# A change to a kernel

A Trainium2 kernel in Tile. Each change is traced through the code before it is run; then its result is given, and at the end why.

## The inputs

From the reference program:

~~~python
D_MODEL = 1024
BATCH = 1
SEQ = 256
DEPTH = 2
DEC_BATCH = 8
DEC_SEQ = 16
PAST_LEN = 128
CHUNK = 64
Q_BLOCK = 128
N_EVEN = (DEPTH + 1) // 2
N_ODD = DEPTH // 2
EPS = 1e-5
ROPE_THETA = 10000.0
N_MOD = 9
D_FF = ((8 * D_MODEL // 3 + 127) // 128) * 128
A_HEAD_DIM = 64
A_HEADS = D_MODEL // (4 * A_HEAD_DIM)
A_V_DIM = 2 * A_HEAD_DIM
A_SCALE = A_HEAD_DIM ** -0.5
MLA_HEADS = D_MODEL // 256
MLA_NOPE = 128
MLA_ROPE = 64
MLA_V = 128
MLA_Q_RANK = 3 * D_MODEL // 8
MLA_KV_RANK = D_MODEL // 4
MLA_SCALE = (MLA_NOPE + MLA_ROPE) ** -0.5
AB_IN = 2 * A_HEADS * 2 * A_HEAD_DIM + A_HEADS * A_V_DIM + MLA_Q_RANK + MLA_KV_RANK + MLA_ROPE
AB_OUT = A_HEADS * A_V_DIM + MLA_HEADS * MLA_V
C_HEAD_DIM = 64
C_HEADS = D_MODEL // C_HEAD_DIM
C_SCALE = C_HEAD_DIM ** -0.5
C_PAST_CHUNKS = 8
C_BAND_PAST = C_PAST_CHUNKS * CHUNK
C_BAND = C_BAND_PAST + CHUNK
REL_CLIP = 128
kernel_name = 'hybrid_streaming_encoder_step'
~~~

The reference program's inputs, by name, type and shape:

~~~text
x_prompt: float32 [1, 256, 1024]
x_sample: float32 [8, 16, 1024]
cache_a_k: float32 [1, 8, 128, 4, 2, 64]
cache_a_v: float32 [1, 8, 128, 4, 128]
cache_mla_latent: float32 [1, 8, 128, 256]
cache_mla_krope: float32 [1, 8, 128, 64]
cache_c_k: float32 [1, 8, 128, 16, 64]
cache_c_v: float32 [1, 8, 128, 16, 64]
c_prompt: float32 [1, 1024]
c_sample: float32 [8, 1024]
ada_w: float32 [2, 1024, 9216]
ada_b: float32 [2, 9216]
norm_g: float32 [2, 3, 1024]
ffn_w_in: float32 [2, 2, 1024, 5632]
ffn_w_out: float32 [2, 2, 2816, 1024]
ab_w_in: float32 [1, 1024, 2240]
a_lambda: float32 [1, 4, 64]
a_subln_g: float32 [1, 128]
mla_q_norm_g: float32 [1, 384]
mla_w_uq: float32 [1, 384, 768]
mla_kv_norm_g: float32 [1, 256]
mla_w_ukv: float32 [1, 256, 1024]
ab_w_out: float32 [1, 1024, 1024]
c_w_in: float32 [1, 1024, 3072]
c_rel_bias: float32 [1, 16, 257]
c_w_out: float32 [1, 1024, 1024]
final_norm_g: float32 [1024]
~~~

## The kernel

This version passes the check below. Parts that the changes do not touch are left out, as marked.

~~~python
import math
from contextlib import ExitStack
import concourse.bass as bass
import concourse.tile as tile
from concourse import mybir
from concourse._compat import with_exitstack
F32 = mybir.dt.float32
F32R = mybir.dt.float32r
BF16 = mybir.dt.bfloat16
AF = mybir.ActivationFunctionType
ALU = mybir.AluOpType
AX = mybir.AxisListType
PSUM = bass.MemoryType.PSUM
DRAM = bass.MemoryType.DRAM
D = 1024
KD = 8
NP = 256
NS = 8
LS = 16
NT = 384
# ... lines 21 to 23 left out
LK = PAST + LS
# ... lines 25 to 32 left out
class Weave:
    def __init__(self, width, ahead=1):
        self.width, self.ahead = width, ahead
        self.queue, self.live, self.done = [], [], set()
        self.turn = 0
        self.left = 0
    def add(self, make, stages, tag=None, need=(), load=None):
        self.queue.append([make, stages, tag, need, load])
        self.left += stages
# ... lines 42 to 55 left out
    def step(self, n=1):
        for _ in range(n):
# ... lines 58 to 86 left out
def kernel_body(
    ctx: ExitStack, tc: tile.TileContext,
    x_prompt, x_sample, cache_a_k, cache_a_v, cache_mla_latent, cache_mla_krope,
    cache_c_k, cache_c_v, c_prompt, c_sample, ada_w, ada_b, norm_g, ffn_w_in, ffn_w_out,
    ab_w_in, a_lambda, a_subln_g, mla_q_norm_g, mla_w_uq, mla_kv_norm_g, mla_w_ukv,
    ab_w_out, c_w_in, c_rel_bias, c_w_out, final_norm_g,
    ident_in, rope_in, pat_in,
    y_p, y_s, a_k_p, a_k_s, a_v_p, a_v_s, lat_p, lat_s, kr_p, kr_s, c_k_p, c_k_s, c_v_p, c_v_s,
):
# ... lines 96 to 109 left out
    cst = ctx.enter_context(tc.tile_pool(name="cst", bufs=1))
    hpool = ctx.enter_context(tc.tile_pool(name="hpool", bufs=1))
    rawp = ctx.enter_context(tc.tile_pool(name="rawp", bufs=4))
    unitp = ctx.enter_context(tc.tile_pool(name="unitp", bufs=3))
    adap = ctx.enter_context(tc.tile_pool(name="adap", bufs=4))
    tmp = ctx.enter_context(tc.tile_pool(name="tmp", bufs=2))
    small = ctx.enter_context(tc.tile_pool(name="small", bufs=6))
    psum = ctx.enter_context(tc.tile_pool(name="psum", bufs=8, space=PSUM))
    N_UNITS, N_ADA, N_EXTRA = 3, 4, 4
    PR, SA = slice(0, NP), slice(NP, NT)
    BANKS = {"d": 4, "b": 3, "ada": 1}
    def bank(tag="b"):
        return psum.tile([128, 512], F32, tag=tag, name="bank", bufs=BANKS[tag])
    def seqs(ap):
        return ap.rearrange("p (s j) -> p s j", j=LS)
    ident = cst.tile([128, 128], F32, name="ident")
    act.dma_start(out=ident, in_=ident_in)
    ones = cst.tile([128, 128], F32, name="ones")
    dve.memset(ones, 1.0)
    epst = cst.tile([128, 1], F32, name="epst")
    dve.memset(epst, EPS)
    scT = cst.tile([128, KD, 32], F32, name="scT")
    dve.memset(scT, 0.0)
    adabT = cst.tile([128, 2, 72], F32, name="adabT")
    ngT = cst.tile([128, 56], F32, name="ngT")
    xT = [cst.tile([128, NT], F32, name=f"xT{d}") for d in range(KD)]
    modT = [cst.tile([128, 72, 9], F32, name=f"modT{l}") for l in range(2)]
    def behind(later, first):
        later, first = (getattr(i, "ins", i) for i in (later, first))
        tc.add_manual_dep(later, first.name, mybir.DependencyInfo(mybir.DependencyClass.NoSync, mybir.DependencyReason.DATA), reason="order")
    class Stream:
# ... lines 141 to 147 stand in the diff
            self.units.append(view)
        def dma(self):
            view = self.units[self.nd]
            t = rawp.tile(list(view.shape), F32, tag="raw", name="raw")
            sp.dma_start(out=t, in_=view)
            self.tiles.append(t)
            self.nd += 1
        def split(self):
            src = self.tiles.pop(0)
            h = unitp.tile(src.shape, F32R, tag="wh", name="wh")
            lo = unitp.tile(src.shape, F32R, tag="wl", name="wl")
            parts = act.copy(out=h, in_=src), dve.tensor_tensor(out=lo, in0=src, in1=h.bitcast(F32), op=ALU.subtract)
            if self.after:
                for later, first in zip(parts, self.after):
                    behind(later, first)
                self.after = None
            self.parts[self.ns] = (h, lo)
            self.ns += 1
            while len(self.tiles) < self.depth and self.nd < len(self.units):
                self.dma()
        def ahead(self, held=0):
            while self.ns < min(self.nu - held + N_UNITS, len(self.units)):
                self.split()
        def next(self, held=0):
            self.ahead(held)
            u = self.parts.pop(self.nu)
            self.nu += 1
            return u
    stream = Stream()
    def krows(w):
        return w.rearrange("(k p) f -> p k f", p=128)
    def add_cols(w, c0):
        for k0 in (0, 4):
            stream.add(krows(w)[:, k0:k0 + 4, c0:c0 + 256])
    EARLY = 3
    K_ROWS = ((0, 4), (4, 4), (8, 4), (12, 4), (16, 3), (19, 3))
# ... lines 184 to 192 stand in the diff
        for p in range(3):
            for k0, nk in K_ROWS:
                stream.add(w[:, k0:k0 + nk, p * 256:(p + 1) * 256])
        for d in (6, 7):
            for k0, nk in ((0, 8), (8, 8), (16, 6)):
                stream.add(w[:, k0:k0 + nk, d * 128:(d + 1) * 128])
        if final:
            for k0, nk in K_ROWS:
                stream.add(w[:, k0:k0 + nk, 768:1024])
    def add_tok(w, c0, n):
        for k0 in range(0, KD, 2):
            stream.add(krows(w)[:, k0:k0 + 2, c0:c0 + n])
    def add_out(w, parts):
        for ks in parts:
            for c0 in (0, 512):
                for k0 in ks:
                    stream.add(krows(w)[:, k0:k0 + 2, c0:c0 + 512])
    AB_PARTS = ((4,), (6,), (0, 2))
    C_PARTS = ((0, 2), (4, 6))
    add_ffn(0, 0, EARLY)
    for c0, n in ((1920, 320), (1536, 384), (0, 512), (512, 512), (1024, 512)):
        add_tok(ab_w_in[0], c0, n)
# ... lines 215 to 217 left out
    for t in range(4):
        for part in range(3):
            add_cols(c_w_in[0], part * D + t * 256)
# ... lines 221 to 223 left out
        (wh, wl), (xh, xl) = w, x
# ... lines 225 to 228 left out
    ADA_STEPS, ADA_BATCH = KD + 3, 4
    class Ada:
        def __init__(self):
            self.loads = [(l, m, k) for l, m in ADA for k in range(KD)]
            self.n = 0
            self.tiles = []
# ... lines 235 to 238 left out
        def load(self, pl=None, tag=None):
            l, m, k = self.loads[self.n]
            t = (pl or adap).tile([128, D], F32, tag=tag or "ada", name="ada")
            sp.dma_start(out=t, in_=ada_w[l][k * 128:(k + 1) * 128, m * D:(m + 1) * D])
            self.tiles.append((t, pl))
            self.n += 1
        def ahead(self):
            while self.n < len(self.loads):
                pl = self.extra if self.n // KD <= self.last and self.n % 2 else None
                if sum(p is pl for _, p in self.tiles) >= (N_EXTRA if pl else self.cap):
                    return
                self.load(pl)
        def run(self):
            for l, m in ADA:
                ps = None
                for k in range(KD):
                    self.due.append(k)
                    if len(self.due) >= min(ADA_BATCH, len(self.tiles)) or k == KD - 1 or self.now:
                        ps = ps or bank("ada")
                        for kk in self.due:
                            t, _ = self.tiles.pop(0)
                            for g in range(4):
                                pe.matmul(out=ps[32 * g:32 * g + 32, 0:256], lhsT=scT[:, kk, :], rhs=t[:, g * 256:(g + 1) * 256],
                                          start=(kk == 0), stop=(kk == KD - 1), tile_position=(0, 32 * g))
# ... lines 263 to 265 left out
                mrow = tmp.tile([128, 256], F32, tag="mrow", name="mrow", bufs=1)
                act.copy(out=mrow, in_=ps[:, 0:256])
                yield
                pt = ps[:, 256:512]
                for b in range(2):
                    pe.transpose(out=pt[:, b * 128:(b + 1) * 128], in_=mrow[:, b * 128:(b + 1) * 128], identity=ident)
                yield
                bias = adabT[:, l, m * 8:m * 8 + 8]
                for b in range(2):
                    dve.tensor_tensor(out=modT[l][:, m * 8:m * 8 + 8, :].rearrange("p (g b) s -> p b g s", b=2)[:, b],
                                      in0=pt[:, b * 128:(b + 1) * 128].rearrange("p (g s) -> p g s", s=32)[:, :, 0:9],
                                      in1=bias.rearrange("p (g b) -> p b g", b=2)[:, b].unsqueeze(2).to_broadcast([128, 4, 9]), op=ALU.add)
                self.finish(l, m, 0, KD)
                yield
        def finish(self, l, m, d, n):
            rows = modT[l][:, m * 8 + d:m * 8 + d + n, :]
            if m in (1, 4, 7):
                c = (l * 3 + m // 3) * 8 + d
                dve.tensor_scalar(out=rows, in0=rows, scalar1=1.0, scalar2=None, op0=ALU.add)
                dve.tensor_tensor(out=rows, in0=rows, in1=ngT[:, c:c + n].unsqueeze(2).to_broadcast([128, n, 9]), op=ALU.mult)
            if m in (2, 8):
                dve.tensor_scalar(out=rows, in0=rows, scalar1=0.5, scalar2=None, op0=ALU.mult)
# ... lines 288 to 294 stand in the diff
        def half(self, m, half, tiles):
            ps = bank("ada")
            for k in range(KD):
                for g in range(4):
                    pe.matmul(out=ps[32 * g:32 * g + 32, 0:128], lhsT=scT[:, k, :], rhs=tiles[k // 2][:, k % 2, g * 128:(g + 1) * 128],
# ... lines 300 to 305 stand in the diff
            dve.tensor_tensor(out=modT[0][:, c:c + 4, :], in0=pt.rearrange("p (g s) -> p g s", s=32)[:, :, 0:9],
                              in1=adabT[:, 0, c:c + 4].unsqueeze(2).to_broadcast([128, 4, 9]), op=ALU.add)
            self.finish(0, m, half * 4, 4)
        def step(self, n=1):
            for _ in range(n):
                if self.pos >= self.limit:
                    return
                next(self.it)
                self.pos += 1
        def blocks(self, n):
            n = min(n, KD - self.pos % ADA_STEPS)
            self.now = True
            for _ in range(n):
                self.step()
            self.now = False
        def upto(self, l, m):
            self.limit = ADA_STEPS * (ADA.index((l, m)) + 1)
        def until(self, l, m):
            end = ADA_STEPS * (ADA.index((l, m)) + 1)
            self.limit = max(self.limit, end)
            self.step(end - self.pos)
    ada = Ada()
    def rstd_of(ss, n, dim):
        std = small.tile([128, n], F32, tag="std", name="std")
        act.activation(out=std, in_=ss, func=AF.Sqrt, scale=1.0 / dim, bias=epst)
        rs = small.tile([128, n], F32, tag="rstd", name="rstd")
        dve.reciprocal(out=rs, in_=std)
        return rs
    def warm(x):
        act.activation(out=small.tile([128, 1], F32, tag="warm", name="warm"), in_=x[:, NT - 1:NT], func=AF.Sqrt, scale=0.0, bias=epst)
    hT = [[None] * KD, [None] * KD]
    def new_h(d):
        for i in range(2):
            hT[i][d] = hpool.tile([128, NT], F32R, tag=f"h{i}{d}", name=f"h{i}{d}")
    class Norm:
        def __init__(self, l, j):
            self.mod = modT[l] if l is not None else None
# ... lines 343 to 345 left out
            self.xs = {}
        def full(self, d):
            sq = tmp.tile([128, NT], F32, tag="sq", name="sq", bufs=3)
            act.activation(out=sq, in_=xT[d], func=AF.Square)
# ... lines 350 to 354 left out
            self.scale_s(d)
        def tail(self, d):
            sq = tmp.tile([128, NT], F32, tag="sq", name="sq", bufs=3)
            for tok in (PR, SA):
                act.activation(out=sq[:, tok], in_=xT[d][:, tok], func=AF.Square)
            self.late.append(sq)
        def scale_s(self, d):
            if self.mod is not None:
                g1 = self.mod[:, (self.m0 + 1) * 8 + d, 1:9].unsqueeze(2).to_broadcast([128, NS, LS])
                self.xs[d] = tmp.tile([128, 128], F32, tag=f"xs{d}", name="xs", bufs=1)
                dve.tensor_tensor(out=seqs(self.xs[d]), in0=seqs(xT[d][:, SA]), in1=g1, op=ALU.mult)
        def sums(self, blocks):
            ps = bank()
            parts = [self.acc] + self.late
            for i, b in enumerate(blocks):
                for k, sq in enumerate(parts):
                    pe.matmul(out=ps[:, i:i + 1], lhsT=sq[:, b * 128:(b + 1) * 128], rhs=ones[:, 0:1], start=(k == 0), stop=(k == len(parts) - 1))
            return rstd_of(ps[:, 0:len(blocks)], len(blocks), D)
        def sum_part(self, ps, sq, first=False):
            for b in range(3):
                pe.matmul(out=ps[:, b:b + 1], lhsT=sq[:, b * 128:(b + 1) * 128], rhs=ones[:, 0:1], start=first and b == 0, stop=True, skip_group_check=True)
        def spread(self, rs):
            self.bc = bank()
            for b in range(3):
                pe.matmul(out=self.bc[:, b * 128:(b + 1) * 128], lhsT=rs[:, b:b + 1].to_broadcast([128, 128]), rhs=ident, start=True, stop=True)
            self.bs = tmp.tile([128, 128], F32, tag="bs", name="bs", bufs=1)
            act.copy(out=self.bs, in_=self.bc[:, SA])
        def h(self, ds=range(KD)):
            made = []
            for d in ds:
                new_h(d)
                made.append(self.h_prompt(d, self.bc))
                self.h_sample(d, self.bs)
            return made
        def h_prompt(self, d, bc):
            g1 = self.mod[:, (self.m0 + 1) * 8 + d, 0:1]
            sh = self.mod[:, self.m0 * 8 + d, 0:1]
            u = tmp.tile([128, NP], F32, tag="up", name="up", bufs=2)
            dve.scalar_tensor_tensor(out=u, in0=bc[:, 0:NP], scalar=g1, in1=xT[d][:, PR], op0=ALU.mult, op1=ALU.mult)
            h, lo = hT[0][d][:, PR], hT[1][d][:, PR]
            return (act.activation(out=h, in_=u, func=AF.Identity, bias=sh, scale=1.0),
                    dve.scalar_tensor_tensor(out=lo, in0=u, scalar=sh, in1=h.bitcast(F32), op0=ALU.add, op1=ALU.subtract))
        def h_sample(self, d, bs):
            sh = self.mod[:, self.m0 * 8 + d, 1:9].unsqueeze(2).to_broadcast([128, NS, LS])
            u = tmp.tile([128, 128], F32, tag="us", name="us", bufs=4)
            pool.tensor_tensor(out=u, in0=self.xs[d], in1=bs, op=ALU.mult)
            dve.tensor_tensor(out=seqs(u), in0=seqs(u), in1=sh, op=ALU.add)
            h, lo = hT[0][d][:, SA], hT[1][d][:, SA]
            act.copy(out=h, in_=u)
            pool.tensor_tensor(out=lo, in0=u, in1=h.bitcast(F32), op=ALU.subtract)
        def fill(self):
            pass
    def gate_p(l, mod, d, y):
        x = xT[d][:, PR]
        dve.scalar_tensor_tensor(out=x, in0=y[:, PR], scalar=modT[l][:, mod * 8 + d, 0:1], in1=x, op0=ALU.mult, op1=ALU.add)
    def gate_s(l, mod, d, y):
        x = xT[d][:, SA]
        g = modT[l][:, mod * 8 + d, 1:9].unsqueeze(2).to_broadcast([128, NS, LS])
        t = tmp.tile([128, 128], F32, tag="gt", name="gt")
        dve.tensor_tensor(out=seqs(t), in0=seqs(y[:, SA]), in1=g, op=ALU.mult)
        dve.tensor_tensor(out=x, in0=t, in1=x, op=ALU.add)
    def close(l, mod, ds, ys, norm, hold=3):
        for d, y in zip(ds, ys):
            gate_p(l, mod, d, y)
            gate_s(l, mod, d, y)
            norm.tail(d)
        ada.upto(*norm.filled)
        n = len(ada.tiles)
        with tc.manual_schedule(engines={mybir.EngineType.PE}):
            ps = bank()
            norm.sum_part(ps, norm.acc, True)
            ada.blocks((3 * n + 4) // 8)
            for sq in norm.late:
                norm.sum_part(ps, sq)
            ada.blocks((2 * n + 4) // 8)
            norm.spread(rstd_of(ps[:, 0:3], 3, D))
            ada.blocks(n // 4)
        for d in ds:
            norm.scale_s(d)
        stream.after = norm.h()[hold]
        ada.step(ADA_STEPS - KD)
    def feature_part(banks, k0, slot=None):
        w = stream.next()
        n = w[0].shape[1]
        for kk in range(n):
            k = k0 + kk
            for mi in range(2):
                ms, out = slice(mi * 128, (mi + 1) * 128), banks[mi][:, 0:NT]
                pe.matmul(out=out, lhsT=w[0][:, kk, ms], rhs=hT[0][k], start=(k == 0), stop=False)
                pe.matmul(out=out, lhsT=w[1][:, kk, ms], rhs=hT[0][k], start=False, stop=False)
            if slot and (n == 2 or kk % 2):
                slot()
        for kk in range(n):
            k = k0 + kk
            for mi in range(2):
                pe.matmul(out=banks[mi][:, 0:NT], lhsT=w[0][:, kk, mi * 128:(mi + 1) * 128], rhs=hT[1][k], start=False, stop=(k == KD - 1))
    def feature_group(slot=None):
        banks = [bank("d"), bank("d")]
        for k0 in (0, 4):
            feature_part(banks, k0, slot)
        return banks
    def first_groups():
        groups = [[bank("d"), bank("d")], [bank("d"), bank("d")], [bank(), bank()]]
        for k0 in (0, 4):
            for banks in groups:
                feature_part(banks, k0)
        return groups
    def ffn(l, i, gate_mod, nxt, closing=None, early=(), side=iter(())):
        with ExitStack() as es:
            fp = es.enter_context(tc.tile_pool(name="ffn", bufs=1))
            ft = es.enter_context(tc.tile_pool(name="fft", bufs=2))
            if closing is None:
                ada.extra, ada.last = es.enter_context(tc.tile_pool(name="ffx", bufs=N_EXTRA)), ADA.index(nxt.filled)
            ah = [fp.tile([128, NT], F32R, name=f"ah{k}") for k in range(KF)]
            al = [fp.tile([128, NT], F32R, name=f"al{k}") for k in range(KF)]
            early = list(early or first_groups())
            for p in range(11):
                if p >= 2:
                    next(side, None)
                g = early.pop(0) if early else feature_group()
                s = []
                for mi in range(2):
                    s.append(ft.tile([128, NT], F32, tag="s", name="s"))
                    act.activation(out=s[mi], in_=g[mi][:, 0:NT], func=AF.Silu)
                ada.step()
                u = early.pop(0) if early else feature_group()
                for mi in range(2):
                    k = 2 * p + mi
                    a = ft.tile([128, NT], F32, tag="a", name="a")
                    dve.tensor_tensor(out=a, in0=s[mi], in1=u[mi][:, 0:NT], op=ALU.mult)
                    act.copy(out=ah[k], in_=a)
                    dve.tensor_tensor(out=al[k], in0=a, in1=ah[k].bitcast(F32), op=ALU.subtract)
# ... lines 487 to 489 left out
            for p in range(3):
                y = [bank("d"), bank("d")]
                k0 = 0
                while k0 < KF:
                    w = stream.next()
# ... lines 495 to 510 left out
            for d in (6, 7):
                y = bank("d")
                k0 = 0
                for _ in range(3):
                    w = stream.next()
# ... lines 516 to 523 left out
                if d == 6:
# ... lines 525 to 528 left out
                    warm(xT[6])
            close(l, gate_mod, [7], [y], nxt, 1 if (l, i) == (0, 0) else 3)
            ada.extra = None
    def out_product(y, c, ks, units):
        n = len(ks)
        for i in range(n):
            for j in range(2):
                k, w = ks[i] + j, units[i]
                prod3(y[:, 0:NT], [t[:, j, c:c + 128] for t in w], (hT[0][k], hT[1][k]), i == 0 and j == 0, j == 1 and i == n - 1)
    def out_half(l, ks, d0, mod, slot, done=None, left=None):
        units = [stream.next(i) for i in range(len(ks))]
# ... lines 540 to 555 left out
    def last_out(l, ks, mod, nxt):
# ... lines 557 to 559 left out
        warm(xT[3])
# ... lines 561 to 563 left out
    def split_h(d, src):
        new_h(d)
        act.copy(out=hT[0][d], in_=src)
        dve.tensor_tensor(out=hT[1][d], in0=src, in1=hT[0][d].bitcast(F32), op=ALU.subtract)
    def token_chunk(n, weave, slots):
        ps = [bank("d") for _ in range(3)]
        for ui in range(4):
            w = stream.next()
            for kk in range(2):
                k = 2 * ui + kk
                for b in range(3):
                    bs = slice(b * 128, (b + 1) * 128)
                    prod3(ps[b][:, 0:n], (hT[0][k][:, bs], hT[1][k][:, bs]), [t[:, kk, :] for t in w], k == 0, k == KD - 1)
# ... lines 577 to 580 left out
    def token_cols(slot):
        ps = [bank("d") for _ in range(3)]
        for half in range(2):
            w = stream.next()
            for kk in range(4):
                k = 4 * half + kk
                for b in range(3):
                    bs = slice(b * 128, (b + 1) * 128)
                    prod3(ps[b][:, 0:256], (hT[0][k][:, bs], hT[1][k][:, bs]), [t[:, kk, :] for t in w], k == 0, k == KD - 1)
# ... lines 590 to 594 left out
    def transposes(ps, blocks):
        for i, (src, m) in enumerate(blocks):
            pe.transpose(out=ps[0:m, i * 128:(i + 1) * 128], in_=src, identity=ident)
    QB = ((0, 128), (128, 384))
    PARTS = ((0, 128, 0, 0, 128, True), (128, 256, 128, 0, 128, False), (256, 384, 128, 128, 256, True))
    def soft_rows(S, regions, scale, P, n_rows=128):
        n = len(regions)
        nb = small.tile([n_rows, n], F32, tag="nb", name="nb")
        sm = small.tile([n_rows, n], F32, tag="sm", name="sm")
        for i, (a, b) in enumerate(regions):
            dve.tensor_reduce(out=nb[:, i:i + 1], in_=S[:, a:b], axis=AX.X, op=ALU.max, negate=True)
        if scale != 1.0:
            dve.tensor_scalar(out=nb, in0=nb, scalar1=scale, scalar2=None, op0=ALU.mult)
        for i, (a, b) in enumerate(regions):
            act.activation(out=P[:, a:b], in_=S[:, a:b], func=AF.Exp, bias=nb[:, i:i + 1], scale=scale, accum_out=sm[:, i:i + 1])
        ri = small.tile([n_rows, n], F32, tag="ri", name="ri")
        dve.reciprocal(out=ri, in_=sm)
        return ri
    def scale_rows(P, ri):
        for i, (a, b) in enumerate(QB):
            dve.tensor_scalar(out=P[:, a:b], in0=P[:, a:b], scalar1=ri[:, i:i + 1], scalar2=None, op0=ALU.mult)
    def pt_prompt(P, pl):
        ps = bank()
        transposes(ps, [(P[:, i * 128:(i + 1) * 128], 128) for i in range(3)])
        pt = pl.tile([128, NT], F32, tag="pt", name="pt")
        act.copy(out=pt, in_=ps[:, 0:NT])
        return pt
    def pv_prompt(out, pt, v):
        ps = bank()
# ... lines 624 to 627 left out
    def ab_mixer(nxt):
        with ExitStack() as es:
            one = es.enter_context(tc.tile_pool(name="ab1", bufs=1))
# ... lines 631 to 779 left out
                cl = adap.tile([128, 2, 320], F32, tag="ada", name="cl")
# ... lines 781 to 783 left out
            def b_sample(s2):
# ... lines 785 to 789 left out
                for i in range(2):
# ... lines 791 to 794 left out
                    c0 = NP + (2 * s2 + i) * LS
# ... lines 796 to 892 left out
            def a_sample(s2, hf, kv):
                aqb, akT, av = at["aqb"], at["akT"], at["av"]
                c0 = NP + 2 * s2 * LS
# ... lines 896 to 899 left out
                act.copy(out=kt[:, :, :, 0:128], in_=ps.rearrange("p (i r q) -> p i r q", i=2, r=2))
# ... lines 901 to 909 left out
                dve.tensor_scalar(out=cb, in0=cmb, scalar1=ri, scalar2=None, op0=ALU.mult)
                for i in range(2):
                    c = (2 * s2 + i) * LS
                    act.copy(out=pna[64 * i:64 * i + 64, s2, c:c + LS], in_=P[64 * i:64 * i + 64, 128:LK])
# ... lines 914 to 917 left out
                act.copy(out=pt, in_=ps[:, 0:256].rearrange("p (a q) -> p a q", a=2))
# ... lines 919 to 931 left out
                dve.tensor_copy(out=orawa[:, 2 * hf:2 * hf + 2, c0:c0 + 2 * LS].rearrange("p h (i q) -> p h i q", i=2),
                                in_=ps[:, 0:64].rearrange("p (i h q) -> p h i q", i=2, h=2))
                yield
            def a_norm(hf):
                ps = bank()
                for h in range(2):
                    sq = tmp.tile([128, NT], F32, tag="sq", name="sq", bufs=3)
                    act.activation(out=sq, in_=orawa[:, 2 * hf + h, :], func=AF.Square)
                    for b in range(3):
                        c = 3 * h + b
                        pe.matmul(out=ps[:, c:c + 1], lhsT=sq[:, b * 128:(b + 1) * 128], rhs=ones[:, 0:1], start=True, stop=True)
                rs = rstd_of(ps[:, 0:6], 6, 128)
                yield
                for h in range(2):
                    bc = bank()
                    for b in range(3):
                        c = 3 * h + b
                        pe.matmul(out=bc[:, b * 128:(b + 1) * 128], lhsT=rs[:, c:c + 1].to_broadcast([128, 128]), rhs=ident, start=True, stop=True)
                    o = twoa.tile([128, NT], F32, tag="on", name="on")
                    dve.scalar_tensor_tensor(out=o, in0=orawa[:, 2 * hf + h, :], scalar=g08, in1=bc[:, 0:NT], op0=ALU.mult, op1=ALU.mult)
# ... lines 952 to 956 left out
            ss = small.tile([128, 3], F32, tag="ssl", name="ssl")
            for b in range(3):
                sq = tmp.tile([128, NT], F32, tag="sq", name="sq", bufs=3)
                act.activation(out=sq[:, 0:256], in_=ps[b][:, 0:256], func=AF.Square, accum_out=ss[:, b:b + 1])
            rl = rstd_of(ss, 3, 256)
            for b in range(3):
                lat = lat2 if b == 2 else twob.tile([128, 256], F32, tag="tok", name="lat")
                krt = twob.tile([128, 64], F32, tag="krt", name="krt")
                dve.scalar_tensor_tensor(out=lat, in0=ps[b][:, 0:256], scalar=rl[:, b:b + 1], in1=kvg, op0=ALU.mult, op1=ALU.mult)
                rows_out(lat, lat_p, lat_s, b)
                roped(krt.unsqueeze(1), ps[b][:, 256:320].unsqueeze(1), b, 1)
# ... lines 968 to 973 left out
            ss = small.tile([128, 3], F32, tag="ssl", name="ssl")
            for b in range(3):
                sq = tmp.tile([128, NT], F32, tag="sq", name="sq", bufs=3)
                act.activation(out=sq, in_=ps[b][:, 0:NT], func=AF.Square, accum_out=ss[:, b:b + 1])
            rl = rstd_of(ss, 3, 384)
            for b in range(3):
                cqn = twob.tile([128, 384], F32, tag="tok", name="cqn")
                dve.scalar_tensor_tensor(out=cqn, in0=ps[b][:, 0:NT], scalar=rl[:, b:b + 1], in1=qg, op0=ALU.mult, op1=ALU.mult)
# ... lines 982 to 994 left out
            for s2 in range(4):
                weave.add(lambda s2=s2: b_sample(s2), 6, f"bs{s2}", ("ql", "bp0", "bp1", "bp2", "bp3"))
            weave.until(*cqt)
            at["aqT"] = None
            for ci, (gen, name) in enumerate(((aq_gen, "aq"), (ak_gen, "ak"))):
                ps = token_chunk(512, weave, 24 - 8 * ci)
                if ci == 0:
                    weave.until(*bqn_t, *bqr_t, "ql")
                    at["aqT"] = one.tile([128, 4, NP], F32, tag="cqT", name="aqT")
                    at["aqb"] = one.tile([128, 4, NS, 32], F32, tag="wukT", name="aqb")
# ... lines 1005 to 1020 left out
            for b in range(3):
                (act.copy if b != 1 else dve.tensor_copy)(out=av[:, b, :], in_=ps[b])
                rows_out(av[:, b, :], a_v_p, a_v_s, b)
            weave.add(b_up, 4, "bu", [f"bs{i}" for i in range(4)])
# ... lines 1025 to 1050 left out
    def toeplitz():
        e = tmp.tile([128, 384], F32, tag="sq", name="e", bufs=3)[0:16]
        sp.dma_start(out=e[:, 127:384], in_=c_rel_bias[0])
        dve.tensor_copy(out=e[:, 0:127], in_=e[:, 127:128].to_broadcast([16, 127]))
        yield
        rows = toep.rearrange("(q h j) -> h q j", q=128, h=16)
        for q in range(0, 128, 32):
            sp.dma_start(out=rows[:, q:q + 32, :], in_=e.unsqueeze(1).to_broadcast([16, 32, 384]))
# ... lines 1059 to 1062 left out
    def c_mixer(nxt):
        with ExitStack() as es:
            one = es.enter_context(tc.tile_pool(name="c1", bufs=1))
            two = es.enter_context(tc.tile_pool(name="c2", bufs=2))
            weave = Weave(WC)
            oraw = one.tile([128, KD, NT], F32, name="oraw")
            cqb = one.tile([128, KD, NS, 32], F32, name="cqb")
            pn = one.tile([128, 4, 128], F32, name="pn")
            bs = one.tile([128, 4, LK], F32, name="bs")
            for i in range(2):
                for h in range(4):
                    r = 64 * i + 16 * h
                    sp.dma_start(out=bs[r:r + 16, :, :], in_=toep_ap(127 + h * 384, [[16 * 384 - 1, 16], [4 * 384, 4], [1, LK]]))
            def tok_out(src, dst_p, dst_s, b, cols):
                sp.dma_start(out=dst_p[b * 128:(b + 1) * 128, cols] if b < 2 else dst_s[:, PAST - LS:PAST, cols], in_=src)
            def k_gen(ckT, b, tok):
                ps = bank()
                transposes(ps, [(tok[:, i * 128:(i + 1) * 128], 128) for i in range(2)])
                act.copy(out=ckT[:, :, b * 128:(b + 1) * 128], in_=ps[:, 0:256].rearrange("p (h q) -> p h q", h=2))
# ... lines 1082 to 1087 left out
            def c_prompt(qT, ckT, cv, pr, bt):
# ... lines 1089 to 1105 left out
                for hp in range(2):
# ... lines 1107 to 1109 left out
                    act.copy(out=pt, in_=ps[:, 0:NT])
# ... lines 1111 to 1113 left out
                for a, blk, c0, st, sp_ in ((0, 0, 0, True, True), (128, 0, 128, True, False), (128, 1, 256, False, True)):
                    for hp in range(2):
                        r = slice(64 * hp, 64 * hp + 64)
                        c = (2 * lp + hp) * 64
                        pe.matmul(out=ps[r, a:a + 128], lhsT=cv[:, blk, c:c + 64], rhs=pts[hp][:, c0:c0 + 128], start=st, stop=sp_, tile_position=(0, 64 * hp))
                dve.tensor_copy(out=oraw[:, pr, PR], in_=ps[:, 0:256])
# ... lines 1120 to 1126 left out
            def c_sample(ckT, cv, s2, t, kv):
                cols = slice(t * 256, (t + 1) * 256)
                c0 = NP + 2 * s2 * LS
                kt = two.tile([128, 2, 2, LK], F32, tag="kts", name="kts", bufs=NSC)
                pool.tensor_copy(out=kt[:, :, :, 128:LK], in_=ckT[:, :, c0:c0 + 2 * LS].rearrange("p r (i j) -> p i r j", i=2))
                ps = bank()
                transposes(ps, [(kv[:, 0, i, r * 128:(r + 1) * 128], 128) for i in range(2) for r in range(2)])
                act.copy(out=kt[:, :, :, 0:128], in_=ps.rearrange("p (i r q) -> p i r q", i=2, r=2))
# ... lines 1135 to 1140 left out
                dve.tensor_tensor(out=S[:, 0:LK], in0=S[:, 0:LK], in1=bs[:, t, :], op=ALU.add)
                P = two.tile([128, LK], F32, tag="Ps", name="Ps", bufs=NSC)
                ri = soft_rows(S, ((0, LK),), 1.0, P)
                for i in range(2):
                    c = (2 * s2 + i) * LS
                    act.copy(out=pn[64 * i:64 * i + 64, s2, c:c + LS], in_=P[64 * i:64 * i + 64, 128:LK])
# ... lines 1147 to 1150 left out
                act.copy(out=pt, in_=ps[:, 0:256].rearrange("p (a q) -> p a q", a=2))
# ... lines 1152 to 1160 left out
                dve.tensor_scalar(out=o, in0=ps[:, 0:128], scalar1=ri, scalar2=None, op0=ALU.mult)
                for j, dst in enumerate((c_k_s, c_v_s)):
                    sp.dma_start(out=dst[2 * s2:2 * s2 + 2, 0:PAST - LS, cols].rearrange("s l c -> l s c"), in_=kv[LS:PAST, j])
                yield
                ps = bank()
                pe.transpose(out=ps[:, 0:128], in_=o, identity=ident)
                v = ps[:, 0:128].rearrange("p (i r h j) -> p r i h j", i=2, r=2, h=2)
                for hp in range(2):
                    r = slice(64 * hp, 64 * hp + 64)
                    (act.copy if hp else dve.tensor_copy)(out=oraw[r, 2 * t:2 * t + 2, c0:c0 + 2 * LS].rearrange("p r (i j) -> p r i j", i=2), in_=v[r, :, :, hp, :])
                yield
            for t in range(4):
# ... lines 1173 to 1180 left out
                qT = two.tile([128, 2, NP], F32, tag="qT", name="qT")
                for mi in range(2):
                    act.activation(out=qT[:, mi, :], in_=ps[mi][:, PR], func=AF.Copy, scale=C_SCALE)
                    for hp in range(2):
                        r = slice(64 * hp, 64 * hp + 64)
                        dve.tensor_scalar(out=cqb[r, 2 * t + mi, :, 16 * hp:16 * hp + 16], in0=seqs(ps[mi][r, SA]), scalar1=C_SCALE, scalar2=None, op0=ALU.mult)
# ... lines 1187 to 1189 left out
                for b in range(3):
                    tok = two.tile([128, 256], F32, tag="tok", name="tok", bufs=4)
                    (act.copy if b != 1 else dve.tensor_copy)(out=tok, in_=ps[b][:, 0:256])
# ... lines 1193 to 1199 left out
                for b in range(3):
                    (act.copy if b != 1 else dve.tensor_copy)(out=cv[:, b, :], in_=ps[b][:, 0:256])
# ... lines 1202 to 1206 left out
                    for s2 in (2 * i, 2 * i + 1):
                        weave.add(lambda got, s2=s2, t=t, ckT=ckT, cv=cv: c_sample(ckT, cv, s2, t, got), 5, f"cs{s2}{t}", load=lambda s2=s2, t=t: s_load(s2, t))
            weave.until(*[f"cp{i}" for i in range(4)], *[f"cs{s}{t}" for s in range(4) for t in range(2)])
            for h in range(4):
                split_h(h, oraw[:, h, :])
            ada.until(1, 5)
            out_part(1, C_PARTS[0], 5, weave.over(8))
            weave.drain(lambda: ada.step())
            for h in range(4, 8):
                split_h(h, oraw[:, h, :])
            last_out(1, C_PARTS[1], 5, nxt)
    norms = {}
    for l in range(2):
        for j in range(3):
            norms[l, j] = Norm(l, j)
            norms[l, j].first, norms[l, j].wants, norms[l, j].filled = (l, 3 * j + 1), (l, 3 * j), (l, 3 * j + 2)
    with tc.tile_pool(name="start", bufs=1) as st:
        crow = st.tile([9, D], F32, name="crow")
# ... lines 1225 to 1285 stand in the diff
    ada.upto(0, 6)
    ada.cap = 2
    ab_mixer(norms[0, 2])
    ada.cap = N_ADA
    ada.upto(1, 0)
    ffn(0, 1, 8, norms[1, 0], side=toeplitz())
    ada.upto(1, 3)
    ffn(1, 0, 2, norms[1, 1])
    ada.upto(1, 6)
    c_mixer(norms[1, 2])
    fin = ctx.enter_context(tc.tile_pool(name="fin", bufs=1))
    ytok = fin.tile([128, 3, D], F32, name="ytok")
    def gained(d, i):
        tok, n = (PR, SA)[i], (2, 1)[i]
        xg = fin.tile([128, n * 128], F32, tag=f"xg{i}", name="xg", bufs=2)
        (dve if d == KD - 1 else pool).tensor_scalar(out=xg, in0=xT[d][:, tok], scalar1=ngT[:, 48 + d:49 + d], scalar2=None, op0=ALU.mult)
        return xg
    def rows(d, i, xg):
        n = (2, 1)[i]
        ps = bank()
        for b in range(n):
            pe.transpose(out=ps[:, b * 128:(b + 1) * 128], in_=xg[:, b * 128:(b + 1) * 128], identity=ident)
        act.copy(out=ytok[:, 2 * i:2 * i + n, d * 128:(d + 1) * 128], in_=ps[:, 0:n * 128].rearrange("p (b f) -> p b f", b=n))
    class Final(Norm):
# ... lines 1310 to 1317 left out
        def fill(self):
            for _ in range(2):
# ... lines 1320 to 1322 left out
    def finish(ah, al):
        w2 = slice(768, 1024)
        room = [adap.tile([128, D], F32, tag="ada", name="room") for _ in range(2)]
        gtok, gate, gx = room[0][:, 0:256], room[0][:, 256:512].rearrange("p (a f) -> p a f", a=2), room[0][:, 512:1024].rearrange("p (a f) -> p a f", a=2)
        sp.dma_start(out=gtok, in_=final_norm_g[w2].unsqueeze(0).to_broadcast([128, 256]))
        for j in range(2):
            dve.tensor_copy(out=seqs(gate[:, j, :]), in_=modT[1][:, 8 * 8 + 6 + j, 1:9].unsqueeze(2).to_broadcast([128, NS, LS]))
        warm(xT[5])
        for d in (6, 7):
            y = bank("d")
            k0 = 0
            while k0 < KF:
                w = stream.next()
                n = w[0].shape[1]
                for kk in range(n):
                    k = k0 + kk
                    prod3(y[:, PR], [t[:, kk, :] for t in w], (ah[k][:, PR], al[k][:, PR]), k == 0, k == KF - 1)
# ... lines 1340 to 1343 left out
            act.activation(out=sq[:, PR], in_=xT[d][:, PR], func=AF.Square)
            final.late.append(sq)
            final.todo.append((d, 0, gained(d, 0)))
            if d == 6:
                ps = bank()
                transposes(ps, [(gate[:, 0, :], 128), (gate[:, 1, :], 128), (xT[6][:, SA], 128), (xT[7][:, SA], 128)])
                act.copy(out=gx, in_=ps.rearrange("p (a f) -> p a f", a=2))
                ps = bank()
                pe.matmul(out=ps[:, 0:1], lhsT=final.acc[:, SA], rhs=ones[:, 0:1], start=True, stop=True)
                part = fin.tile([128, 1], F32, name="part")
                dve.tensor_scalar(out=part, in0=ps[:, 0:1], scalar1=1.0 / D, scalar2=EPS, op0=ALU.mult, op1=ALU.add)
        rs = final.sums((0, 1))
        while final.todo:
            final.fill()
        for b in range(2):
            dve.tensor_scalar(out=ytok[:, b, :], in0=ytok[:, b, :], scalar1=rs[:, b:b + 1], scalar2=None, op0=ALU.mult)
            sp.dma_start(out=y_p[b * 128:(b + 1) * 128, :], in_=ytok[:, b, :])
        y = bank("d")
        k0 = 0
        while k0 < KF:
            w = stream.next()
            n = w[0].shape[1]
            for kk in range(n):
                k = k0 + kk
                prod3(y[:, 0:256], (ah[k][:, SA], al[k][:, SA]), [t[:, kk, :] for t in w], k == 0, k == KF - 1)
            k0 += n
        t, junk = room[1][:, 0:256], room[1][:, 256:512]
        ss = fin.tile([128, 1], F32, name="ss")
        dve.tensor_tensor(out=t, in0=y[:, 0:256], in1=gx[:, 0, :], op=ALU.mult)
        dve.tensor_tensor(out=t, in0=t, in1=gx[:, 1, :], op=ALU.add)
        act.activation(out=junk, in_=t, func=AF.Square, accum_out=ss)
        dve.tensor_tensor(out=ytok[:, 2, w2], in0=t, in1=gtok, op=ALU.mult)
        std = small.tile([128, 1], F32, tag="std", name="std")
        act.activation(out=std, in_=ss, func=AF.Sqrt, scale=1.0 / D, bias=part)
        rs = small.tile([128, 1], F32, tag="rstd", name="rstd")
        dve.reciprocal(out=rs, in_=std)
        act.activation(out=ytok[:, 2, 0:384], in_=ytok[:, 2, 0:384], func=AF.Copy, scale=rs)
        dve.tensor_scalar(out=ytok[:, 2, 384:1024], in0=ytok[:, 2, 384:1024], scalar1=rs, scalar2=None, op0=ALU.mult)
        sp.dma_start(out=y_s, in_=ytok[:, 2, :])
    ffn(1, 1, 8, final, finish)
_INS = ['x_prompt', 'x_sample', 'cache_a_k', 'cache_a_v', 'cache_mla_latent', 'cache_mla_krope',
        'cache_c_k', 'cache_c_v', 'c_prompt', 'c_sample', 'ada_w', 'ada_b', 'norm_g', 'ffn_w_in', 'ffn_w_out',
        'ab_w_in', 'a_lambda', 'a_subln_g', 'mla_q_norm_g', 'mla_w_uq', 'mla_kv_norm_g', 'mla_w_ukv',
        'ab_w_out', 'c_w_in', 'c_rel_bias', 'c_w_out', 'final_norm_g']
# ... lines 1388 to 1391 left out
def _constants():
    import numpy as np
    ident = np.eye(128, dtype=np.float32)
    pos = np.concatenate([np.arange(NP), np.tile(np.arange(PAST, PAST + LS), NS)]).astype(np.float32)
# ... lines 1396 to 1404 left out
    return {"ident": ident, "rope": rope, "pat": pat.reshape(128, 128)}
# ... lines 1406 to 1424 left out
~~~

## The check

Each version is built for the chip and then run in the instruction-level simulator with its race detector on. The run must end, and the outputs must be finite and agree with the reference within bounds. A version can fail by a data race, a semaphore race, a deadlock, NaN or inf, wrong values, a read of memory that it has not written, or a refusal by the build. The simulator fills memory that was never written with NaN and refuses most reads of bytes that still belong to an earlier tile. Tile gives a tile its slot at its first write; tiles of one tag take their slots in the order in which the code first writes them, while other ready work may be reordered; a deadlock over slots is found when the kernel is built.

## Change 1, to the kernel above

~~~diff
--- before.py
+++ after.py
@@ -141,7 +141,7 @@
         def __init__(self):
             self.units = []
             self.nd = self.ns = self.nu = 0
-            self.depth = 2
+            self.depth = 4
             self.after = None
             self.tiles, self.parts = [], {}
         def add(self, view):
@@ -184,9 +184,11 @@
     def add_ffn(l, i, early=0, final=False):
         groups = [half * DFF + p * 256 for p in range(11) for half in range(2)]
         w = krows(ffn_w_in[l, i])
+        n = 2 if (l, i) == (0, 0) else 4
         for k0 in (0, 4):
             for c0 in groups[:early]:
-                stream.add(w[:, k0:k0 + 4, c0:c0 + 256])
+                for k in range(k0, k0 + 4, n):
+                    stream.add(w[:, k:k + n, c0:c0 + 256])
         for c0 in groups[early:]:
             add_cols(ffn_w_in[l, i], c0)
         w = krows(ffn_w_out[l, i])
@@ -288,7 +290,7 @@
         def half_load(self, pl, m, half):
             tiles = []
             for k in range(0, KD, 2):
-                t = pl.tile([128, 2, 512], F32, tag="half", name="half", bufs=10)
+                t = pl.tile([128, 2, 512], F32, tag="half", name="half", bufs=12)
                 sp.dma_start(out=t, in_=ada_w[0][k * 128:(k + 2) * 128, m * D + half * 512:m * D + half * 512 + 512].rearrange("(k p) f -> p k f", p=128))
                 tiles.append(t)
             return tiles
@@ -300,6 +302,8 @@
                               start=(k == 0), stop=(k == KD - 1), tile_position=(0, 32 * g))
             mrow = tmp.tile([128, 256], F32, tag="mrow", name="mrow", bufs=1)
             act.copy(out=mrow[:, 0:128], in_=ps[:, 0:128])
+            return ps, mrow
+        def half_mod(self, m, half, ps, mrow):
             pt = ps[:, 256:384]
             pe.transpose(out=pt, in_=mrow[:, 0:128], identity=ident)
             c = m * 8 + half * 4
@@ -1225,61 +1229,96 @@
         sp.dma_start(out=crow[0:1, :], in_=c_prompt)
         sp.dma_start(out=crow[1:9, :], in_=c_sample)
         arow = st.tile([72, 2, 128], F32, name="arow")
-        pool.dma_start(out=arow, in_=ada_b.rearrange("l (t p) -> t l p", p=128))
+        act.dma_start(out=arow, in_=ada_b.rearrange("l (t p) -> t l p", p=128))
         grow = st.tile([56, 128], F32, name="grow")
-        pool.dma_start(out=grow[0:48, :], in_=norm_g.rearrange("l j (t p) -> (l j t) p", p=128))
-        pool.dma_start(out=grow[48:56, :], in_=final_norm_g.rearrange("(t p) -> t p", p=128))
+        act.dma_start(out=grow[0:48, :], in_=norm_g.rearrange("l j (t p) -> (l j t) p", p=128))
+        act.dma_start(out=grow[48:56, :], in_=final_norm_g.rearrange("(t p) -> t p", p=128))
         xtok = st.tile([128, 3, D], F32, name="xtok")
         for b in range(3):
             sp.dma_start(out=xtok[:, b, :], in_=xp_in[b * 128:(b + 1) * 128, :] if b < 2 else xs_in)
-        scale0 = ada.half_load(st, 1, 0)
-        stream.dma()
-        shift0 = ada.half_load(st, 0, 0)
-        stream.dma()
+        scale0, shift0 = ada.half_load(st, 1, 0), ada.half_load(st, 0, 0)
+        for _ in range(4):
+            stream.dma()
         scale1 = ada.half_load(st, 1, 1)
-        srow = st.tile([9, D], F32, name="srow")
-        act.activation(out=srow, in_=crow, func=AF.Silu)
-        ps = bank()
-        for k in range(KD):
-            pe.transpose(out=ps[:, 32 * k:32 * k + 9], in_=srow[:, k * 128:(k + 1) * 128], identity=ident[0:9, 0:9])
-        dve.tensor_copy(out=scT[:, :, 0:9], in_=ps[:, 0:256].rearrange("p (k s) -> p k s", s=32)[:, :, 0:9])
-        ps = bank()
-        for l in range(2):
-            pe.transpose(out=ps[:, 72 * l:72 * l + 72], in_=arow[:, l, :], identity=ident[0:72, 0:72])
-        pe.transpose(out=ps[:, 144:200], in_=grow, identity=ident[0:56, 0:56])
-        dve.tensor_copy(out=adabT.rearrange("p l t -> p (l t)"), in_=ps[:, 0:144])
-        dve.tensor_copy(out=ngT, in_=ps[:, 144:200])
-        ss0 = small.tile([128, 3], F32, tag="ssl", name="ssl")
-        for b in range(3):
-            junk = st.tile([128, D], F32, name="junk")
-            act.activation(out=junk, in_=xtok[:, b, :], func=AF.Square, accum_out=ss0[:, b:b + 1])
-        rs = rstd_of(ss0, 3, D)
         norm = norms[0, 0]
-        for d in range(KD):
+        with tc.manual_schedule(engines={mybir.EngineType.PE, mybir.EngineType.Activation, mybir.EngineType.DVE, mybir.EngineType.Pool}):
+            idle = bank("d")
+            def keep(n):
+                for _ in range(n):
+                    pe.matmul(out=idle[:, 0:128], lhsT=ones, rhs=ones, start=True, stop=True)
+            keep(10)
+            srow = st.tile([9, D], F32, name="srow")
+            act.activation(out=srow, in_=crow, func=AF.Silu)
             ps = bank()
+            for k in range(KD):
+                pe.transpose(out=ps[:, 32 * k:32 * k + 9], in_=srow[:, k * 128:(k + 1) * 128], identity=ident[0:9, 0:9])
+            dve.tensor_copy(out=scT[:, :, 0:9], in_=ps[:, 0:256].rearrange("p (k s) -> p k s", s=32)[:, :, 0:9])
+            ss0 = small.tile([128, 3], F32, tag="ssl", name="ssl")
             for b in range(3):
-                pe.transpose(out=ps[:, b * 128:(b + 1) * 128], in_=xtok[:, b, d * 128:(d + 1) * 128], identity=ident)
-            (act.copy if d % 2 else dve.tensor_copy)(out=xT[d], in_=ps[:, 0:NT])
-        norm.spread(rs)
-        ada.half(1, 0, scale0)
-        for d in range(4):
-            norm.scale_s(d)
-        stream.split()
-        ada.half(0, 0, shift0)
-        norm.h(range(4))
-        shift1 = ada.half_load(st, 0, 1)
-        early = [[bank("d"), bank("d")], [bank("d"), bank("d")], [bank(), bank()]]
-        feature_part(early[0], 0)
-        ada.half(1, 1, scale1)
-        for d in range(4, 8):
-            norm.scale_s(d)
-        feature_part(early[1], 0)
-        ada.half(0, 1, shift1)
-        norm.h(range(4, 8))
-        feature_part(early[2], 0)
-        for banks in early:
-            feature_part(banks, 4)
-        stream.depth = 4
+                junk = st.tile([128, D], F32, name="junk")
+                act.activation(out=junk, in_=xtok[:, b, :], func=AF.Square, accum_out=ss0[:, b:b + 1])
+            keep(6)
+            for d in range(KD):
+                ps = bank()
+                for b in range(3):
+                    pe.transpose(out=ps[:, b * 128:(b + 1) * 128], in_=xtok[:, b, d * 128:(d + 1) * 128], identity=ident)
+                (act.copy if d > 3 and d % 2 else dve.tensor_copy)(out=xT[d], in_=ps[:, 0:NT])
+                if d == 3:
+                    rs = rstd_of(ss0, 3, D)
+            ps = bank()
+            for l in range(2):
+                pe.transpose(out=ps[:, 72 * l:72 * l + 72], in_=arow[:, l, :], identity=ident[0:72, 0:72])
+            pe.transpose(out=ps[:, 144:200], in_=grow, identity=ident[0:56, 0:56])
+            dve.tensor_copy(out=adabT.rearrange("p l t -> p (l t)"), in_=ps[:, 0:144])
+            dve.tensor_copy(out=ngT, in_=ps[:, 144:200])
+            keep(2)
+            norm.spread(rs)
+            ups = [st.tile([128, NP], F32, name=f"up{d}") for d in range(KD)]
+            uss = [st.tile([128, 128], F32, name=f"us{d}") for d in range(KD)]
+            def scaled(d):
+                norm.scale_s(d)
+                pool.tensor_tensor(out=uss[d], in0=norm.xs[d], in1=norm.bs, op=ALU.mult)
+                dve.scalar_tensor_tensor(out=ups[d], in0=norm.bc[:, 0:NP], scalar=modT[0][:, 8 + d, 0:1], in1=xT[d][:, PR], op0=ALU.mult, op1=ALU.mult)
+            def shifted(d):
+                new_h(d)
+                sh, us = modT[0][:, d, 0:1], uss[d]
+                dve.tensor_tensor(out=seqs(us), in0=seqs(us), in1=modT[0][:, d, 1:9].unsqueeze(2).to_broadcast([128, NS, LS]), op=ALU.add)
+                act.activation(out=hT[0][d][:, PR], in_=ups[d], func=AF.Identity, bias=sh, scale=1.0)
+                act.copy(out=hT[0][d][:, SA], in_=us)
+                dve.scalar_tensor_tensor(out=hT[1][d][:, PR], in0=ups[d], scalar=sh, in1=hT[0][d][:, PR].bitcast(F32), op0=ALU.add, op1=ALU.subtract)
+                pool.tensor_tensor(out=hT[1][d][:, SA], in0=us, in1=hT[0][d][:, SA].bitcast(F32), op=ALU.subtract)
+            def modulation(m, half, tiles, n):
+                made = ada.half(m, half, tiles)
+                keep(n)
+                ada.half_mod(m, half, *made)
+            modulation(1, 0, scale0, 2)
+            for d in range(4):
+                scaled(d)
+            keep(10)
+            modulation(0, 0, shift0, 2)
+            stream.split()
+            keep(5)
+            shifted(0)
+            shifted(1)
+            early = [[bank("d"), bank("d")], [bank("d"), bank("d")], [bank(), bank()]]
+            feature_part(early[0], 0)
+            shifted(2)
+            shifted(3)
+            feature_part(early[0], 2)
+            shift1 = ada.half_load(st, 0, 1)
+            for k0 in (0, 2):
+                feature_part(early[1], k0)
+            modulation(1, 1, scale1, 0)
+            for d in range(4, KD):
+                scaled(d)
+            for k0 in (0, 2):
+                feature_part(early[2], k0)
+            modulation(0, 1, shift1, 0)
+            for d in range(4, KD):
+                shifted(d)
+            for banks in early:
+                for k0 in (4, 6):
+                    feature_part(banks, k0)
         ada.ahead()
     ada.upto(0, 3)
     ffn(0, 0, 2, norms[0, 1], early=early)
~~~

### Trace

1. Hunks in order.
 - `Stream.depth` starts at 4 instead of 2, against `rawp` (bufs=4, tag `raw`).
 - `add_ffn` splits the early units of ffn (0,0) into two-row units.
 - Tag `half` goes from 10 to 12 slots in pool `start`.
 - `Ada.half` is cut in two, `half` returning `ps, mrow` and `half_mod` doing the transpose and the modulation rows (bank `ada`, `mrow`, `modT[0]`).
 - The start block moves three loads from `pool` to `act`, regroups the SP loads, and opens a manual order over PE, Activation, DVE and Pool. It adds the `idle` bank (tag `d`), eight `up{d}` and eight `us{d}` tiles, and `scaled`, `shifted` and `modulation`.

2. Does the order of units match the consumers? For (0,0), `n = 2`, `k0 = 0` queues g0 k0, g0 k2, g1 k0, g1 k2, g2 k0, g2 k2. `k0 = 4` then queues g0 k4, g0 k6, and so on: 12 units. The consumers are `feature_part(early[0], 0)`, `(early[0], 2)`, then `for k0 in (0, 2)` on `early[1]` and on `early[2]`. Last comes `for banks in early: for k0 in (4, 6)`. The sequence is identical. In `feature_part`, `n = w[0].shape[1]` is 2, `start=(k == 0)` fires only in each bank's first part and `stop=(k == KD - 1)` only in the part with k0=6. Other ffns take `n = 4`, for which `range(k0, k0 + 4, 4)` yields the old single unit. Matched from first to last.

3. Raw and split slots. Four `stream.dma()` calls fill the four `raw` slots. The lone `stream.split()` pops unit 0, leaving 3 tiles, then loads unit 4 into the slot whose readers are that split. At call i of `next`, `ns` rises to i+3. The newest `wh`/`wl` is unit i+2, which reuses the slot of unit i-1, read by call i-1's matmuls. Call 0: units 1 and 2 take fresh slots. Call 1: unit 3 waits on call 0, already earlier on PE. Call 11: no units beyond those queued are required. Every claim waits on an earlier instruction only.

4. Could the `half` slots lock? `scale0`, `shift0` and `scale1` are 4+4+4 = 12 tiles. `shift1` makes 13 to 16 and takes slots of `scale0`, whose readers are the matmuls of `modulation(1, 0, ...)`, well before `shift1 = ada.half_load(st, 0, 1)`. SP is not in the manual list. Raw loads written ahead of `shift1` go up to unit 7, which needs split 3, made by `feature_part(early[0], 2)`, also earlier. The program order is itself a deadlock-free order.

5. The `d` banks are the sharper question: `idle` plus four early banks is five tiles on four slots. The fifth, `early[1][1]`, is first written by `feature_part(early[1], 0)`. The last write to `idle` that is emitted is `keep(5)`, before `shifted(0)`; both later `modulation` calls pass `n = 0`, so `keep(0)` emits nothing. The release therefore precedes the fifth claim on the same PE order. Had either later call passed 2, that order would have been circular; it does not.

6. The `b` banks (3). The scT transposes, eight xT banks and the bias bank are all copied out in program order. `norm.bc` stays live through `ups[d]` for d = 4..7. `early[2]`'s two banks are first written after that loop, and even with `bc` live the total is three. Tag `ada`: each `half` follows the previous `half_mod`, which has read its `pt`.

7. `half`/`half_mod` in detail. Four column tiles at `tile_position=(0, 32 * g)` write 32 partitions each of columns 0:128. The zero region is per quadrant, so each k==0 start clears only its own quadrant, as the Trainium skill states for PSUM. `act.copy` fills `mrow[:, 0:128]`, and the transpose reads just that. Its target `ps[:, 256:384]` shares the bank, but the copy precedes it through `mrow`. Nothing accumulates afterwards, so cleared bits do no harm. `mrow` has one slot; its next writer waits on the transpose. `pt` and `c` are both defined inside `half_mod`. Sound.

8. Are the modulation operands written before use? `adabT` and `ngT` are copied before `norm.spread(rs)`, hence before any `half_mod`, which reads `adabT` and, for m=1, `ngT` in `finish`. `scaled(0..3)` reads rows 8..11, produced by `modulation(1, 0)`; `scaled(4..7)` reads 12..15 after `modulation(1, 1)`. `shifted(0..3)` reads rows 0..3 after `modulation(0, 0)`; `shifted(4..7)` follows `modulation(0, 1)`. The value of `m0` for norm (0,0) stands in left-out lines. The new code's `8 + d` and `d` agree with j=0.

9. hT reads. `feature_part(early[0], 0)` reads k = 0, 1 after `shifted(0)`, `shifted(1)`; the part with k0=2 follows `shifted(2)` and `shifted(3)`. The parts with k0=4 and 6 follow all of `shifted(4..7)`. Each `shifted` writes both PR and SA of both `hT` halves. No part runs ahead of its rows.

10. Same arithmetic? Formerly u = bc·g·x, h = u + sh, lo = (u + sh) − h; `ups` holds u and the two PR lines are the same. SA: `uss = xs * bs`, then the shift added in place by DVE, `act.copy`, and Pool's subtraction: also the same. `ups[d]` and `uss[d]` are separate tiles per d, so delaying `shifted` overwrites nothing. Pool touches only `xs`, `bs`, `uss` and `hT`, all SBUF; `ups` takes just `bc` from PSUM. Operands are legal, and all start at partition 0.

11. `keep`: fp32 `ones` by `ones`, [128,128], into `idle[:, 0:128]`, with start and stop both true. `ones` is memset by DVE earlier. Nobody reads `idle`, the writers are one engine in order, and the bank is otherwise untouched, so no collision. It is a clock-warming device; outputs do not see it.

12. xT and rs. d = 0..3 copy on DVE, 5 and 7 on Activation, the rest on DVE: all eight tiles written. `rstd_of(ss0, 3, D)` runs after the three `accum_out` squares. `spread` follows it. The `act` DMA loads are plain fp32 copies without cast, which the HWDGE queues allow.

13. Space. `start`: crow 4096, arow 1024, grow 512, xtok 12288, srow 4096, junk 4096, half 49152, up 8192, us 4096 = 87552 bytes. Ffn (0,0), opened on the same outer pools once `start` closes, holds 88 tiles' worth less simply stated: `ah`/`al` 44 × 1536 = 67584, tags `s` and `a` 4 × 1536 = 6144, and `ffx` 4 × 4096 = 16384, total 90112. The phrase "88 tiles' worth" is wrong: 90112 bytes is 88 KiB. The passing code fits that, so 87552 fits too.

14. Cross-engine waits under the manual order: Activation's split copy in call 1 waits on PE call 0, which waits on `shifted(0..1)` issued earlier on every engine. DVE's `ups[4]` waits on `modulation(1, 1)`, whose PE work waits on `scale1`, an SP load queued at the start. Every wait points backward in the text.

15. Weighing: no fault was found on the printed lines. The riskiest new access is the fifth `d` bank, `early[1][1]`, taking the slot of `idle`; it is closed by `keep(5)` being the last emitted write to `idle`, with `modulation(1, 1, scale1, 0)` adding none. What remains is how the builder treats a four-engine manual order. The forecast is that the version will pass.

Verdict before the run: it passes the check (chance of passing: 86 in 100).

### Result

The version passed the check.

## Why change 1 passed

A near version deadlocked:

~~~text
DeadlockException: Deadlock detected!
Tile bank_395 (needed by I-470, InstMatmult from kernel.py::447) is waiting for a slot of tag 'd' of pool 'psum' (bufs=4); all of that tag's slots are held by bank_151, bank_392, bank_393, bank_394.
Tile wh_480 (needed by I-482, InstTensorCopy from kernel.py::159) is waiting for a slot of tag 'wh' (without tag= or offset=, a tile's tag is its name) of pool 'unitp' (bufs=3); all of that tag's slots are held by wh_404, wh_436, wh_462.
[cut]
~~~

From that version to this one:

~~~diff
--- before.py
+++ after.py
@@ -1314,6 +1314,5 @@
             for k0 in (0, 2):
                 feature_part(early[2], k0)
-            modulation(0, 1, shift1, 2)
-            keep(6)
+            modulation(0, 1, shift1, 0)
             for d in range(4, KD):
                 shifted(d)
~~~

The narrow spot is tag `d` of `psum`, with four banks. `idle` plus the two banks of `early[0]` and the two of `early[1]` make five tiles. The fifth, `early[1][1]`, can take only the slot of `idle`, and PE is held in written order by the manual schedule. `keep(5)` is the last emitted write to `idle`, and it stands before `feature_part(early[0], 0)`. `modulation(1, 1, scale1, 0)` and `modulation(0, 1, shift1, 0)` pass 0, so `keep(n)` emits nothing there. The slot is therefore free once earlier PE work ends.

The near version had `modulation(0, 1, shift1, 2)` and `keep(6)`, eight more matmuls into `idle` written after the claim of the fifth bank. Its message shows `bank_395` waiting for tag `'d'`, held by `bank_151` and three others. `bank_151` is likely `idle`, the other three `early[0]` and `early[1][0]`, and `bank_395` likely `early[1][1]`. The blocked matmul stands ahead of the writes that must end before the slot is released. The wait of `wh_480` is likely a consequence, since the held weight tiles are read by matmuls behind the blocked one.

The bank counts and order come from the code; that a slot is held until its tile's last access, from the message and Tile's release rule.

On a chip. No chip run of this version is shown, and a pass in the simulator leaves that open.

The trace in hindsight. Step 5 decided it: five tiles on four `d` slots, closed by `keep(5)` and the two calls with 0. It even foresaw that a later call passing 2 would be circular, which the near version's run bears out. The recounts hold: 12 units, `shift1` as `half` tiles 13 to 16, raw loads up to unit 7, 87552 and 90112 bytes. Step 13 withdraws its own "88 tiles' worth". Step 8 left `m0` to left-out lines, and step 13's ffn total omits whatever left-out lines add. The result settles step 15's doubt about the four-engine manual order for this build, and `m0` as far as the check reaches.

To carry over. When filler matmuls write a PSUM tile that shares a tag with working banks under a manual PE order, find the tile's last emitted write and check that it stands before the first write of the tile that needs its slot.
